# A change to a kernel

A Trainium2 kernel in Tile. Each change is traced through the code before it is run; then its result is given, and at the end why.

## The inputs

From the reference program:

~~~python
D_MODEL = 1024
BATCH = 1
SEQ = 1024
DEPTH = 1
N_MEM = 256
D_MIX = D_MODEL
ML_HEADS = 4
ML_DH = D_MIX // 2 // ML_HEADS
ML_W = ML_HEADS * ML_DH
ML_CHUNK = 64
CONV_W = 4
FX_HEADS = 8
FX_DH = (D_MIX - ML_W) // FX_HEADS
FX_W = FX_HEADS * FX_DH
Q_BLOCK = 128
X_HEADS = 4
X_DH = D_MODEL // X_HEADS
D_FF = 4 * D_MODEL
EPS = 1e-6
IN_SIZES = (2 * ML_W, ML_W, ML_W, ML_HEADS, ML_HEADS, FX_W, FX_W, FX_W, FX_HEADS)
IN_COLS = 4 * ML_W + 2 * ML_HEADS + 3 * FX_W + FX_HEADS
kernel_name = "hymba_mlstm_fox_hybrid"
_drawn_inputs = setup_inputs
def setup_inputs(seed: int = 0) -> dict:
    key = jax.random.key(seed)
    ks = jax.random.split(key, 24)
    f32 = jnp.float32
    def w(k, shape, fan_in):
        return jax.random.normal(k, shape, f32) * (fan_in ** -0.5)
    def gain(k, shape):
        return 1.0 + 0.1 * jax.random.normal(k, shape, f32)
    def small(k, shape):
        return 0.01 * jax.random.normal(k, shape, f32)
    return {
        "x": jax.random.normal(ks[0], (BATCH, SEQ, D_MODEL), f32),
        "mem": jax.random.normal(ks[1], (BATCH, N_MEM, D_MODEL), f32),
        "ln1": gain(ks[2], (DEPTH, D_MODEL)),
        "w_in": w(ks[3], (DEPTH, D_MODEL, IN_COLS), D_MODEL),
        "ml_conv_w": w(ks[4], (DEPTH, CONV_W, 2 * ML_W), CONV_W),
        "ml_conv_b": small(ks[5], (DEPTH, 2 * ML_W)),
        "ml_b_i": small(ks[6], (DEPTH, ML_HEADS)),
        "ml_b_f": 3.0 + 0.1 * jax.random.normal(ks[7], (DEPTH, ML_HEADS), f32),
        "ml_norm": gain(ks[8], (DEPTH, ML_W)),
        "fx_b_f": 3.0 + 0.1 * jax.random.normal(ks[9], (DEPTH, FX_HEADS), f32),
        "w_out": w(ks[10], (DEPTH, D_MIX, D_MODEL), D_MIX),
        "ln_x": gain(ks[11], (DEPTH, D_MODEL)),
        "ln_mem": gain(ks[12], (DEPTH, D_MODEL)),
        "w_xq": w(ks[13], (DEPTH, D_MODEL, D_MODEL), D_MODEL),
        "w_xkv": w(ks[14], (DEPTH, D_MODEL, 2 * D_MODEL), D_MODEL),
        "w_xo": w(ks[15], (DEPTH, D_MODEL, D_MODEL), D_MODEL),
        "ln2": gain(ks[16], (DEPTH, D_MODEL)),
        "w_ff1": w(ks[17], (DEPTH, D_MODEL, D_FF), D_MODEL),
        "w_ff2": w(ks[18], (DEPTH, D_FF, D_MODEL), D_FF),
        "ln_f": gain(ks[19], (D_MODEL,)),
    }
def setup_inputs(seed=0):
    import zlib
    import numpy as np
    out = dict(_drawn_inputs(seed))
    spreads = {}
    factors = {'ml_conv_b': 8.0,
     'ml_b_i': 64.0,
     'ml_b_f': 30.192,
     'fx_b_f': 31.696,
     'ln_x': 5.23,
     'ln_mem': 3.704}
    for name, (base, spread) in spreads.items():
        noise = np.random.default_rng([zlib.crc32(name.encode()), seed]).standard_normal(out[name].shape)
        drawn = base * np.exp(spread * noise) if base else spread * noise
        out[name] = __import__('jax').numpy.asarray(drawn.astype(out[name].dtype))
    for name, factor in factors.items():
        out[name] = (out[name] * factor).astype(out[name].dtype)
    return out
~~~

## The kernel

This version passes the check below. Parts that the changes do not touch are left out, as marked.

~~~python
from contextlib import ExitStack
import numpy as np
import concourse.bass as bass
import concourse.tile as tile
from concourse import mybir
from concourse._compat import with_exitstack
F32 = mybir.dt.float32
F32R = mybir.dt.float32r
AF = mybir.ActivationFunctionType
ALU = mybir.AluOpType
PSUM = bass.MemoryType.PSUM
DRAM = bass.MemoryType.DRAM
P = 128
T = 1024
TH = 512
D = 1024
KT = D // P
NM = 256
MLH = 4
FXH = 8
FXD = 64
XH = 4
# ... lines 23 to 34 left out
def hybrid_layer(ctx: ExitStack, tc: tile.TileContext, a: dict, out: bass.AP):
    nc = tc.nc
    v, s, g = nc.vector, nc.scalar, nc.gpsimd
    pool = ctx.enter_context(tc.tile_pool(name="sb", bufs=1))
    psum = ctx.enter_context(tc.tile_pool(name="ps", bufs=1, space=PSUM))
    dram = ctx.enter_context(tc.tile_pool(name="dr", bufs=1, space=DRAM))
# ... lines 41 to 44 left out
    def sb(tag, shape, bufs, dt=F32):
        return pool.tile(shape, dt, tag=tag, name=name(tag), bufs=bufs)
    def act(dt=F32R):
        return sb("act", [P, 8, TH], 7, dt)
    def quarters(dt=F32):
        t = act(dt).rearrange("p (i a) b -> p i (a b)", i=4)
        return [t[:, i] for i in range(4)]
    BUFS = dict(a=1, b=2, c=2, d=2, e=2, f=2, p=2, y=1)
    def w4(shape=(P, 1024), dt=F32):
        t = sb("w4", [P, 1024], 5, dt)[: shape[0]]
        return t.rearrange("p (a b) -> p a b", b=shape[2]) if len(shape) == 3 else t
    def z4():
        return sb("z4", [P, T + 3], 2)
    def w2(tag, n=512, dt=F32, p=P):
# ... lines 59 to 79 stand in the diff
    ones = const("ones", [P, 1])
    g.memset(ones, 1.0)
    ident = const("ident", [P, P])
    g.memset(ident, 1.0)
    g.affine_select(out=ident, in_=ident, pattern=[[-1, P]], compare_op=ALU.is_equal, fill=0.0, base=0, channel_multiplier=1)
# ... lines 85 to 90 left out
    half = const("half", [P, 8])
    g.memset(half, -0.5)
    vec = const("vec", [P, a["vec"].shape[1]])
    def split(hi, lo, src, scale=None):
        if scale is None:
            s.activation(hi, src, AF.Copy)
            return v.tensor_tensor(out=lo, in0=src, in1=hi.bitcast(F32), op=ALU.subtract)
        else:
            s.activation(hi, src, AF.Copy, scale=scale)
            return v.scalar_tensor_tensor(out=lo, in0=src, scalar=scale, in1=hi.bitcast(F32), op0=ALU.mult, op1=ALU.subtract)
    aid = [v]
    spare = {}
    def rotate(*tags):
        spare[tags] = spare.get(tags, -1) + 1
        return w2(tags[spare[tags] % len(tags)])
    def weights(src, n=1024):
        return weight_parts(weight_load(src, n))
    def weight_load(src, n=1024):
        raw = sb("wr", [P, 1024], 2)[:, :n]
        load(raw, src)
        return raw
    def weight_parts(raw):
        n = raw.shape[1]
        hi = sb("wh", [P, 1024], 3, F32R)[:, :n]
        lo = sb("wl", [P, 1024], 3, F32R)[:, :n]
        parts = 2 if aid[0] is g else 1
# ... lines 117 to 119 left out
        for i in range(parts):
            c = slice(i * n // parts, (i + 1) * n // parts)
            (v if i else aid[0]).tensor_tensor(out=lo[:, c], in0=raw[:, c], in1=hi[:, c].bitcast(F32), op=ALU.subtract)
        return hi, lo
    def mm3(ps, w, x, first, last, more=False):
        nc.tensor.matmul(ps, w[1], x[0], start=first, stop=False, skip_group_check=more)
        nc.tensor.matmul(ps, w[0], x[1], start=False, stop=False, skip_group_check=more)
        nc.tensor.matmul(ps, w[0], x[0], start=False, stop=last, skip_group_check=more)
# ... lines 128 to 137 stand in the diff
        v.tensor_scalar(out=t, in0=t, scalar1=-0.5, scalar2=1.5, op0=ALU.mult, op1=ALU.add)
        v.tensor_tensor(out=out_, in0=y, in1=t, op=ALU.mult)
    def spread(ps, cols, n):
        for t in range(n):
            nc.tensor.matmul(ps[:, t * P : (t + 1) * P], cols[:, t : t + 1].broadcast_to([P, P]), ident, start=True, stop=True)
# ... lines 143 to 145 left out
    def square_sum(acc, x, first, by=s, add=v):
        sq = acc if first else w2("c")[:, : x.shape[-1]]
        if by is s:
            s.activation(sq, x, AF.Square)
        else:
            by.tensor_tensor(out=sq, in0=x, in1=x, op=ALU.mult)
        if not first:
            add.tensor_tensor(out=acc, in0=sq, in1=acc, op=ALU.add)
    def rsqrt_row(acc, r, nt, parts=1, bank=None):
        bank = bank or ov_
        ps = bank()
        for t in range(nt):
            for e in range(parts):
                at = (e * nt + t) * P
                nc.tensor.matmul(ps[:, t : t + 1], acc[:, at : at + P], ones, start=e == 0, stop=e == parts - 1)
        rsqrt_cols(r, ps[:, :nt], 1.0 / D, nt)
        rb = bank()
        spread(rb, r, nt)
        return rb[:, : nt * P]
    row = const("row", [P, T])
    rcol = const("rcol", [P, 8])
    def proj(w, x, tiles, kn=KT, order=None, into=None):
        wv = both(w, lambda t: t.rearrange("p (k c) -> p k c", k=kn))
        for half, n in order or [(hf, n) for n in range(tiles) for hf in range(2)]:
            ps = mm() if into is None else into
            for k in range(kn):
                mm3(ps, both(wv, lambda t: t[:, k, n * P : (n + 1) * P]), both(x[half], lambda t: t[:, k]), k == 0, k == kn - 1)
            yield n, half, ps
    VEC = {}
    at = 0
    for n_, w_ in (("ln1", 8), ("ln_x", 8), ("ln_mem", 8), ("ln2", 8), ("ln_f", 8), ("conv_w", 32), ("conv_b", 8), ("ml_norm", 4), ("b_i", 1), ("b_f", 1)):
        VEC[n_] = at
        at += w_
# ... lines 179 to 202 stand in the diff
            mm3(ps[:, :NM], both(w, lambda t: t[:, k]), (hm[:, 0, k], hm[:, 1, k]), k == 0, k == KT - 1)
        lo = w2("p", NM)
        with tc.high_priority():
            v.tensor_tensor(out=lo, in0=ps[:, :NM], in1=row_m, op=ALU.mult)
        hi = w2("p", NM, F32R)
# ... lines 208 to 214 stand in the diff
            for k in range(KT):
                x = (hm[:, 0, k, t * P : (t + 1) * P], hm[:, 1, k, t * P : (t + 1) * P])
                mm3(ps, x, both(ws[k // 4], lambda z: z[:, k % 4]), k == 0, k == KT - 1)
            o = w2("p", dt=F32R).rearrange("p (e c) -> p e c", e=2)
            with tc.high_priority():
                split(o[:, 0], o[:, 1], ps, rcol_m[:, t : t + 1])
            load(vxd[hd, :, :, t], o.bitcast(F32))
    xa = act(F32)
# ... lines 223 to 288 stand in the diff
    for src, dst in ((slice(0, 4), 0), (slice(4, 16), 64)):
        n_ = src.stop - src.start
        split(wg[:, :, dst : dst + n_], wg[:, :, dst + 32 : dst + 32 + n_], wg_raw[:, :, src])
    lf, ii, e, q = (t[:GW] for t in quarters())
    for hf in range(2):
        ps = mm()
        for k in range(KT):
            for p_ in (1, 0):
                nc.tensor.matmul(ps, wg[:, k], h[hf][p_][:, k], start=k == 0 and p_ == 1, stop=k == KT - 1 and p_ == 0)
        sl = slice(hf * TH, hf * TH + TH)
        for dst, q0, b in ((ii, 0, "b_i"), (lf, 64, "b_f")):
# ... lines 300 to 306 stand in the diff
    poly = log1p_poly()
    v.tensor_scalar(out=q, in0=e, scalar1=poly[0], scalar2=poly[1], op0=ALU.mult, op1=ALU.add)
    v.tensor_tensor(out=q, in0=q, in1=e, op=ALU.mult)
    for c in poly[2:]:
        v.scalar_tensor_tensor(out=q, in0=q, scalar=c, in1=e, op0=ALU.add, op1=ALU.mult)
# ... lines 312 to 328 left out
    for dst, src in ((gcol, rel), (emc, top)):
        tps = ov_()
        for j in range(8):
            nc.tensor.transpose(tps[:, j * MLH : (j + 1) * MLH], src[0:MLH, j * P : (j + 1) * P], ident[:MLH, :MLH])
        s.activation(dst.rearrange("p a b -> p (a b)"), tps[:, : 8 * MLH], AF.Copy if dst is gcol else AF.Exp, scale=1.0 if dst is gcol else -1.0)
    decay = dram.tile([2, 2, GW, T], F32, name="decay")
    cut = (w4(dt=F32R)[:GW], w4(dt=F32R)[:GW])
    for sign in range(2):
# ... lines 337 to 411 stand in the diff
            cols = col("m", 8, 1)
            m0, self.m1, self.n, wc = (cols[:, i:j] for i, j in ((0, 1), (1, 2), (2, 3), (4, 8)))
            load(m0, rows[hd : hd + 1, TH - 1 : TH].broadcast_to([P, 1]))
            s.activation(wc, gcol[:, 0:4, hd], AF.Exp, bias=m0)
            v.tensor_scalar(out=wc, in0=wc, scalar1=float(P) ** -0.5, scalar2=None, op0=ALU.mult)
# ... lines 417 to 423 stand in the diff
            v.tensor_tensor(
                out=kw.rearrange("p (j c) -> p j c", j=4),
                in0=kt.rearrange("p (j c) -> p j c", j=4),
                in1=wc.rearrange("p (j o) -> p j o", o=1).broadcast_to([P, 4, P]),
                op=ALU.mult,
# ... lines 429 to 435 stand in the diff
            for j in range(4):
                nc.tensor.matmul(ps[:, 256:257], kw[:, j * P : (j + 1) * P], ones, start=j == 0, stop=j == 3, skip_group_check=True)
            c32 = w2("c", P)
            s.activation(c32, ps[:, P : 2 * P], AF.Copy)
            v.tensor_tensor(out=c32, in0=ps[:, 0:P], in1=c32, op=ALU.add)
            c2 = w2("y", 2 * P, F32R)
            self.c = c2[:, 0:P], c2[:, P:]
            v.tensor_copy(self.n, ps[:, 256:257])
            split(*self.c, c32)
        def carry(self):
            hd, q = self.hd, self.q
# ... lines 447 to 453 stand in the diff
            g.tensor_tensor(out=den, in0=q[0][:, TH:].bitcast(F32), in1=q[1][:, TH:].bitcast(F32), op=ALU.add)
            v.scalar_tensor_tensor(out=den, in0=den, scalar=self.n, in1=e, op0=ALU.mult, op1=ALU.mult)
            self.num1, self.den1 = num, den
        def half(self, hf):
# ... lines 458 to 470 stand in the diff
                s.activation(wt[:, c0:], nmb[:, c0:], AF.Exp, bias=gcol[:, j, hd : hd + 1])
                n_ = d0 * P + P - c0
                g.affine_select(out=wt[:, c0 : c0 + n_], in_=wt[:, c0 : c0 + n_], pattern=[[1, n_]], compare_op=ALU.is_ge, fill=0.0, base=c0 - d0 * P, channel_multiplier=-1)
                v.scalar_tensor_tensor(out=wt[:, c0:], in0=sp[:, c0:], scalar=float(P) ** -0.5, in1=wt[:, c0:], op0=ALU.mult, op1=ALU.mult)
                wh, wl = w2("d", dt=F32R), w2("e", dt=F32R)
# ... lines 476 to 482 left out
            if hf:
                nsb = self.num1
                v.tensor_tensor(out=nsb, in0=num, in1=nsb, op=ALU.add)
                s.activation(sq, nsb, AF.Square)
            else:
# ... lines 488 to 512 stand in the diff
                v.scalar_tensor_tensor(out=y, in0=og[:, hf * TH : hf * TH + TH], scalar=1.0, in1=y, op0=ALU.add, op1=ALU.mult)
                yh, yl = w2("y", dt=F32R), y.bitcast(F32R)
# ... lines 515 to 551 stand in the diff
                nc.tensor.matmul(sp[:, : c2 - c0], qs[:, it], kh[:, c0:c2], start=False, stop=c1 < wid)
                if c1 == wid:
# ... lines 554 to 591 stand in the diff
        for p_ in range(2):
            load(t[:, p_, : k1 - k0].bitcast(F32), mix[hf, p_, :, k0:k1])
        return [(t[:, 0, k], t[:, 1, k]) for k in range(k1 - k0)]
    def mix_tile(k, hf):
        t = w2("b", dt=F32R), w2("c", dt=F32R)
        for p_ in range(2):
            load(t[p_].bitcast(F32), mix[hf, p_, :, k])
        return t
    def out_proj(w_src, src, hf, sink):
        kn = len(src)
        per = w_src.shape[2] // (kn * P)
        for n in range(KT):
            if n % per == 0:
                w = both(weights(w_src[n // per], kn * per * P), lambda t: t.rearrange("p (k c) -> p k c", k=kn))
            at_ = n % per * P
# ... lines 607 to 609 left out
            sink(n, hf, ps)
            yield
    def half_sink(n, hf, ps):
        t = rotate("p", "a")
        load(t, a["x"][:, n, hf * TH : hf * TH + TH])
# ... lines 615 to 699 stand in the diff
        hi, lo = act(), act()
        acc = w2("b")
        def full_sink(n, hf, ps):
            t = rotate("p", "d", "e")
            load(t, x1d[hf, :, n])
            v.tensor_tensor(out=t, in0=ps, in1=t, op=ALU.add)
            done = load(x1d[hf, :, n], t)
# ... lines 707 to 713 left out
    def cross_head(hd, hf, oh, ol):
# ... lines 715 to 727 left out
        pts = [(w2("d", dt=F32R), w2("e", dt=F32R)) for _ in range(2)]
# ... lines 729 to 731 left out
        for i in range(4):
            sp = sps[i // 2]
# ... lines 734 to 747 left out
        for kk in range(2):
            n = 2 * hd + kk
            ov = ov_()
            for m in range(2):
                mm3(ov, both(vx_parts, lambda z: z[:, m, kk * P : (kk + 1) * P]), pts[m], m == 0, m == 1)
            split(oh[:, n], ol[:, n], ov)
    os_ = []
    for hf in range(2):
        oh, ol = act(), act()
        for hd in range(XH):
# ... lines 758 to 764 stand in the diff
        y = ys[hf]
        acc = w2("b")
        for n in range(KT):
            for _, _, ps in proj(weights(a["w_xo"][n]), os_, 1, order=[(hf, 0)]):
                t = rotate("p", "y", "a")
                load(t, x1d[hf, :, n])
                v.tensor_tensor(out=y[n], in0=ps, in1=t, op=ALU.add)
                square_sum(acc, y[n], n == 0)
            load(x2d[:, n // 2, n % 2, hf], y[n])
        if hf == 0:
            rbs.append(rsqrt_row(acc, col("r", 4), 4))
    NB = 8
# ... lines 777 to 786 stand in the diff
        t = act()
        return t[:, 0:4], t[:, 4:8]
    H = {c: h_tile() for c in ("11", "21")}
    def raw_pair(p_, n0, n1):
        raws = [sb("wr", [P, 1024], 2) if p_ % 2 else z4()[:, :1024] for _ in range(2)]
        for raw, n in zip(raws, (n0, n1)):
# ... lines 793 to 797 left out
    def left_up(p_, group):
# ... lines 799 to 802 left out
        hi, lo = (sb(t, [P, 1024], 3, F32R) for t in ("wh", "wl"))
# ... lines 804 to 816 left out
    raws = {}
# ... lines 818 to 821 left out
    for p_ in range(2, NP - 2):
# ... lines 823 to 826 left out
    for at, (p_, i) in enumerate(jobs):
# ... lines 828 to 834 left out
    def cut_h(c, hf, ks=range(4)):
# ... lines 836 to 848 left out
    parts = [[ys[hf][4 * i + k] for k in range(4)] for i in range(2) for hf in range(2)]
# ... lines 850 to 870 left out
    class Pair:
# ... lines 872 to 874 left out
        def add(self, out_, ps, x):
            v.tensor_tensor(out=out_, in0=ps, in1=x, op=ALU.add)
        def run(self, i, l):
            r = H[RIGHTS[i]]
            at_ = {1: "a", 2: "a", 5: "c", 3: "c", 6: "b", 7: "b", 4: "b"}[i]
# ... lines 880 to 909 left out
    def put(dst, x):
        hi = rotate("d", "e").bitcast(F32R)
# ... lines 912 to 917 left out
        to = lambda c: [right[b][ORDER.index(c), :, p_, k] for p_ in range(2)]
# ... lines 919 to 939 left out
    for at, (p_, i) in enumerate(jobs):
# ... lines 941 to 951 left out
    after = [None]
    def left(src):
        q = sb("wr", [P, 1024], 2)
        after[0] = load(q, src)
        q = q.rearrange("p (q c) -> p q c", q=4)
        q21, q11, q12, q22 = (q[:, i] for i in range(4))
        sums = z4()[:, :1024].rearrange("p (q c) -> p q c", q=4)
# ... lines 959 to 963 left out
        hs, ls = (sb(t, [P, 1024], 3, F32R).rearrange("p (q c) -> p q c", q=4) for t in ("wh", "wl"))
# ... lines 965 to 979 left out
    steps = [(b, m) for b in range(NB - 1) for m in range(4)]
# ... lines 981 to 989 left out
        for i, hf in ((0, 1), (1, 0)):
            g.tensor_tensor(out=x[:, i, hf], in0=x[:, i, hf], in1=x[:, 1, 1], op=op)
    for at, (b, m) in enumerate(steps):
# ... lines 993 to 1026 left out
    def finish(acc, hf, c0, wid, parts):
        rb = rsqrt_row(acc, col("r", wid // P), wid // P, parts, bank)
        at_ = slice(hf * TH + c0, hf * TH + c0 + wid)
# ... lines 1030 to 1035 left out
    for hf, c0, c1, order in ((0, 0, TH, range(KT)), (1, 0, 256, range(KT)), (1, 256, TH, (6, 7, 4, 5, 2, 3, 0, 1))):
        wid = c1 - c0
        parts = 1 if wid == TH else 2
        acc = w2("b")
# ... lines 1040 to 1059 left out
def _layout(i):
# ... lines 1061 to 1063 left out
    w_in = f("w_in")[0]
# ... lines 1065 to 1068 left out
    quarters = lambda w: np.ascontiguousarray(w.reshape(2, 2, 128, -1, 2, 128)[[0, 0, 1, 1], :, :, :, [1, 0, 0, 1]].transpose(3, 2, 0, 1, 4)).reshape(-1, 128, 1024)
    pad = lambda x: np.pad(x, (0, 128 - x.size))[:, None]
    vec = np.concatenate(
        [vc(f(n).reshape(-1)) for n in ("ln1", "ln_x", "ln_mem", "ln2", "ln_f")]
        + [f("ml_conv_w")[0].reshape(4, 8, 128).transpose(2, 1, 0).reshape(128, 32)]
        + [vc(f("ml_conv_b")[0]), vc(f("ml_norm")[0]), pad(f("ml_b_i")[0]), pad(np.concatenate([f("ml_b_f")[0], f("fx_b_f")[0]]))],
        axis=1,
    )
# ... lines 1077 to 1107 left out
~~~

## The check

Each version is built for the chip and then run in the instruction-level simulator with its race detector on. The run must end, and the outputs must be finite and agree with the reference within bounds. A version can fail by a data race, a semaphore race, a deadlock, NaN or inf, wrong values, a read of memory that it has not written, or a refusal by the build. The simulator fills memory that was never written with NaN and refuses most reads of bytes that still belong to an earlier tile. Tile gives a tile its slot at its first write; tiles of one tag take their slots in the order in which the code first writes them, while other ready work may be reordered; a deadlock over slots is found when the kernel is built.

## Change 1, to the kernel above

~~~diff
--- before.py
+++ after.py
@@ -59,21 +59,22 @@
         return sb("r_" + tag, [P, 512], BUFS[tag], dt)[:p, :n]
     def col(tag, n=1, bufs=3):
         return sb("c_" + tag, [P, 8], bufs)[:, :n]
-    PBUFS = dict(sc=3, mm=1, m2=1, tp=2, ov=1)
+    PBUFS = dict(mm=2, sc=1, fs=2, tp=1, fo=1, ov=1)
     def ps_tile(tag):
         return psum.tile([P, 512], F32, tag=tag, name=name(tag), bufs=PBUFS[tag])
+    banks = dict(mm=["mm"], sc=["sc"], tp=["tp"])
+    turn = {}
+    def in_turn(use):
+        turn[use] = turn.get(use, -1) + 1
+        return ps_tile(banks[use][turn[use] % len(banks[use])])
     def sc():
-        return ps_tile("sc")
+        return in_turn("sc")
     def tp():
-        return ps_tile("tp")
+        return in_turn("tp")
     def ov_():
         return ps_tile("ov")
-    turn = [0]
-    banks = ["mm", "tp", "m2", "tp"]
     def mm():
-        tag = banks[turn[0] % len(banks)]
-        turn[0] += 1
-        return ps_tile(tag)
+        return in_turn("mm")
     def const(n, shape, dt=F32):
         return pool.tile(shape, dt, tag=n, name=n, bufs=1)
     load = nc.sync.dma_start
@@ -128,10 +129,14 @@
     def both(pair, f):
         return f(pair[0]), f(pair[1])
     def rsqrt_cols(out_, sums, scale, n):
+        for _ in rsqrt_steps(out_, sums, scale, n):
+            pass
+    def rsqrt_steps(out_, sums, scale, n):
         var = col("var", n)
         v.tensor_scalar(out=var, in0=sums, scalar1=scale, scalar2=EPS, op0=ALU.mult, op1=ALU.add)
         y = col("y", n)
         g.tensor_tensor(out=y, in0=var, in1=half[:, :n], op=ALU.pow)
+        yield
         t = col("t", n)
         v.tensor_tensor(out=t, in0=y, in1=y, op=ALU.mult)
         v.tensor_tensor(out=t, in0=t, in1=var, op=ALU.mult)
@@ -179,24 +184,23 @@
     load(vec, a["vec"])
     kxd = dram.tile([XH, P, 2, 2, NM], F32, name="kxd")
     vxd = dram.tile([XH, P, 2, 2, NM], F32, name="vxd")
-    hmd = dram.tile([P, 2, KT, NM], F32, name="hmd")
     row_m = const("row_m", [P, NM])
     rcol_m = const("rcol_m", [P, 2])
+    hm = act().rearrange("p a b -> p (a b)").rearrange("p (e k c) -> p e k c", e=2, k=KT)
     def mem_prepare():
         acc = w2("b")
+        raws = []
         for i in range(KT // 2):
-            raw = w2("f")
-            load(raw.rearrange("p (k c) -> p k c", k=2), a["mem"][:, 2 * i : 2 * i + 2])
-            square_sum(acc, raw, i == 0)
-            hi = w2("p", dt=F32R)
+            raws.append(w2("fe"[i % 2]))
+            load(raws[i].rearrange("p (k c) -> p k c", k=2), a["mem"][:, 2 * i : 2 * i + 2])
+        for i, raw in enumerate(raws):
             for e in range(2):
                 c = slice(e * NM, e * NM + NM)
-                gain = vec[:, VEC["ln_mem"] + 2 * i + e :][:, 0:1]
-                split(hi[:, c], raw[:, c].bitcast(F32R), raw[:, c], gain)
-            for p_, t in enumerate((hi.bitcast(F32), raw)):
-                load(hmd[:, p_, 2 * i : 2 * i + 2], t.rearrange("p (k c) -> p k c", k=2))
-        s.activation(row_m, rsqrt_row(acc, rcol_m, 2, 2), AF.Copy)
-    def mem_keys(hm, n):
+                k = 2 * i + e
+                split(hm[:, 0, k], hm[:, 1, k], raw[:, c], vec[:, VEC["ln_mem"] + k :][:, 0:1])
+            square_sum(acc, raw, i == 0)
+        return acc
+    def mem_keys(n):
         w = both(weights(a["w_xk"][n]), lambda t: t.rearrange("p (k c) -> p k c", k=KT))
         ps = mm()
         for k in range(KT):
@@ -208,7 +212,7 @@
         split(hi, lo.bitcast(F32R), lo)
         load(kxd[n // 2, :, 0, n % 2], hi.bitcast(F32))
         load(kxd[n // 2, :, 1, n % 2], lo)
-    def mem_values(hm, hd):
+    def mem_values(hd):
         ws = [both(weights(a["w_xv"][hd, i]), lambda t: t.rearrange("p (k c) -> p k c", k=4)) for i in range(2)]
         for t in range(2):
             ps = mm()[:, :NM]
@@ -223,66 +227,54 @@
     xb = act(F32)
     xs = [[t[:, k] for k in range(KT)] for t in (xa, xb)]
     h = [(act(), act()), (act(), act())]
-    mlqk = dram.tile([MLH, P, 4, T], F32, name="mlqk")
-    ogd = dram.tile([MLH, P, T], F32, name="ogd")
+    accs = [w2("d"), w2("d")]
+    def load_x(hf, k):
+        load(xs[hf][k], a["x"][:, k, hf * TH : hf * TH + TH])
+    def norm_x(hf):
+        rb = rsqrt_row(accs[hf], col("r", 4), 4)
+        sl = slice(hf * TH, hf * TH + TH)
+        s.activation(row[:, sl], rb, AF.Copy)
+        for k in range(KT):
+            v.scalar_tensor_tensor(out=xs[hf][k], in0=xs[hf][k], scalar=vec[:, VEC["ln1"] + k :][:, 0:1], in1=row[:, sl], op0=ALU.mult, op1=ALU.mult)
+            split(h[hf][0][:, k], h[hf][1][:, k], xs[hf][k])
+    acc_m = mem_prepare()
+    for n in range(8):
+        mem_keys(n)
+        if n == 0:
+            s.activation(row_m, rsqrt_row(acc_m, rcol_m, 2, 2), AF.Copy)
+        for k in (2 * n, 2 * n + 1):
+            load_x(*divmod(k, KT))
+            square_sum(accs[k // KT], xs[k // KT][k % KT], k % KT == 0, add=g)
+        if n == 4:
+            norm_x(0)
+    wg_raw = z4()[:, : KT * 16].rearrange("p (k c) -> p k c", k=KT)
+    load(wg_raw, a["w_gate"])
+    for n in range(XH):
+        mem_values(n)
+        if n == 0:
+            norm_x(1)
     mvd = dram.tile([MLH, P, 8, 2 * P], F32, name="mvd")
     fvd = dram.tile([FXH, P, 8, 2 * FXD], F32, name="fvd")
     fqk = dram.tile([2, 2, 4, P, T], F32, name="fqk")
     def values_sink(dst, n, dim):
         def sink(t, c, ps):
-            o = rotate("b", "a", "d", "e", "f").bitcast(F32R).rearrange("p (h e c) -> p h e c", h=n, e=2)
-            split(o[:, :, 0], o[:, :, 1], ps.rearrange("p (h c) -> p h c", h=n), rcol[:, t : t + 1])
+            o = rotate("b", "d", "e", "f").bitcast(F32R).rearrange("p (h e c) -> p h e c", h=n, e=2)
+            split(o[:, :, 0], o[:, :, 1], ps.rearrange("p (h c) -> p h c", h=n))
             load(dst[n * c : n * c + n, :, t].rearrange("h p c -> p h c"), o.bitcast(F32).rearrange("p h e c -> p h (e c)"))
         return sink
     mv_sink = values_sink(mvd, 2, P)
     fv_sink = values_sink(fvd, 4, FXD)
-    def load_x(hf, i):
-        for k in range(4 * i, 4 * i + 4):
-            load(xs[hf][k], a["x"][:, k, hf * TH : hf * TH + TH])
-    def load_x(hf, k):
-        load(xs[hf][k], a["x"][:, k, hf * TH : hf * TH + TH])
-    raws = [sb("wr", [P, 1024], 2) for _ in range(2)]
-    for k in range(KT):
-        if k % 2 == 0:
-            c = slice(k % 4 * 256, k % 4 * 256 + 512)
-            load(raws[k // 4][:, c], a["w_mv"][0, k // 4, :, c])
-        load_x(0, k)
-    for k in range(KT):
-        load_x(1, k)
-    wg_raw = z4()[:, : KT * 16].rearrange("p (k c) -> p k c", k=KT)
-    load(wg_raw, a["w_gate"])
-    ws = [(sb("wh", [P, 1024], 3, F32R), sb("wl", [P, 1024], 3, F32R)) for _ in range(2)]
-    tiles = [[ps_tile(t)[:, 0:256] for t in ts] for ts in (("mm", "tp", "m2", "tp"), ("sc", "sc", "sc", "mm"))]
-    accs = [w2("b") for _ in range(2)]
-    def cut_x(hf, k):
-        split(h[hf][0][:, k], h[hf][1][:, k], xs[hf][k], vec[:, VEC["ln1"] + k :][:, 0:1])
-    def first_values(hf, k, t):
-        w = both(ws[k // 4], lambda z: z[:, k % 4 * 256 : k % 4 * 256 + 256])
-        mm3(tiles[hf][t], both(h[hf], lambda z: z[:, k, t * P : (t + 1) * P]), w, k == 0, k == KT - 1)
-    def factors(hf):
-        s.activation(row[:, hf * TH : hf * TH + TH], rsqrt_row(accs[hf], rcol[:, 4 * hf : 4 * hf + 4], 4), AF.Copy)
-    for k in range(KT):
-        c = slice(k % 4 * 256, k % 4 * 256 + 256)
-        s.activation(ws[k // 4][0][:, c], raws[k // 4][:, c], AF.Copy)
-        (g if k % 2 == 0 and k else v).tensor_tensor(out=ws[k // 4][1][:, c], in0=raws[k // 4][:, c], in1=ws[k // 4][0][:, c].bitcast(F32), op=ALU.subtract)
-        cut_x(0, k)
-        square_sum(accs[0], xs[0][k], k == 0, g if k % 2 else s)
-        for t in range(4):
-            first_values(0, k, t)
-    factors(0)
-    for k in range(KT):
-        cut_x(1, k)
-    for t in range(4):
-        mv_sink(t, 0, tiles[0][t])
-    for ts in ((0, 1, 2), (3,)):
-        for k in range(KT):
-            for t in ts:
-                first_values(1, k, t)
-    for k in range(KT):
-        square_sum(accs[1], xs[1][k], k == 0)
-    factors(1)
-    for t in range(4, 8):
-        mv_sink(t, 0, tiles[1][t - 4])
+    def token_major(w_src, sink, c):
+        ws = [both(weights(w_src[c, i]), lambda t: t.rearrange("p (k c) -> p k c", k=4)) for i in range(2)]
+        for t in range(8):
+            hf, tt = divmod(t, 4)
+            ps = mm()[:, 0:256]
+            for k in range(KT):
+                x = both(h[hf], lambda z: z[:, k, tt * P : (tt + 1) * P])
+                mm3(ps, x, both(ws[k // 4], lambda z: z[:, k % 4]), k == 0, k == KT - 1)
+            sink(t, c, ps)
+            if t % 2:
+                yield
     GW = 12
     wg = w4((P, KT, P), F32R)
     g.memset(wg.bitcast(F32), 0.0)
@@ -300,7 +292,6 @@
             t = w2("c", p=GW)
             s.activation(t, ps[q0 + 32 : q0 + 32 + GW], AF.Copy)
             v.tensor_tensor(out=t, in0=ps[q0 : q0 + GW], in1=t, op=ALU.add)
-            v.tensor_tensor(out=t, in0=t, in1=row[:GW, sl], op=ALU.mult)
             v.tensor_scalar(out=dst[:, sl], in0=t, scalar1=vec[0:GW, VEC[b] : VEC[b] + 1], scalar2=None, op0=ALU.add)
     s.activation(e, lf, AF.Abs)
     s.activation(e, e, AF.Exp, scale=-1.0)
@@ -337,75 +328,67 @@
         split(cut[0], cut[1], cum, 1.0 - 2.0 * sign)
         for p_ in range(2):
             load(decay[sign, p_], cut[p_].bitcast(F32))
-    def token_major(w_src, sink, cs=(0, 1)):
-        for c in cs:
-            ws = [both(weights(w_src[c, i]), lambda t: t.rearrange("p (k c) -> p k c", k=4)) for i in range(2)]
-            for t in range(8):
-                hf, tt = divmod(t, 4)
-                ps = mm()[:, 0:256]
-                for k in range(KT):
-                    x = both(h[hf], lambda z: z[:, k, tt * P : (tt + 1) * P])
-                    mm3(ps, x, both(ws[k // 4], lambda z: z[:, k % 4]), k == 0, k == KT - 1)
-                sink(t, c, ps)
+    def some(steps, n):
+        for _ in range(n):
+            if next(steps, 0) == 0:
+                return
+    def merged(*threads):
+        done = [0] * len(threads)
+        while any(done[i] < n for i, (_, n) in enumerate(threads)):
+            i = min((i for i in range(len(threads)) if done[i] < threads[i][1]), key=lambda i: (done[i] + 0.5) / threads[i][1])
+            done[i] += 1
+            if next(threads[i][0], 0) == 0:
+                done[i] = threads[i][1]
+            else:
+                yield
     def conv_silu(n, dst):
         w = weights(a["w_in"][n])
         z = z4()
         g.memset(z[:, 0:3], 0.0)
         for _, hf, ps in proj(w, h, 1):
-            v.tensor_tensor(out=z[:, 3 + hf * TH : 3 + hf * TH + TH], in0=ps, in1=row[:, hf * TH : hf * TH + TH], op=ALU.mult)
+            s.activation(z[:, 3 + hf * TH : 3 + hf * TH + TH], ps, AF.Copy)
+            if hf == 0:
+                yield
         y = z4()[:, :T]
         cw = VEC["conv_w"] + 4 * n
-        v.tensor_scalar(out=y, in0=z[:, 0:T], scalar1=vec[:, cw : cw + 1], scalar2=vec[:, VEC["conv_b"] + n : VEC["conv_b"] + n + 1], op0=ALU.mult, op1=ALU.add)
+        s.activation(y, z[:, 0:T], AF.Identity, scale=vec[:, cw : cw + 1], bias=vec[:, VEC["conv_b"] + n : VEC["conv_b"] + n + 1])
         for j in range(1, 4):
             v.scalar_tensor_tensor(out=y, in0=z[:, j : j + T], scalar=vec[:, cw + j : cw + j + 1], in1=y, op0=ALU.mult, op1=ALU.add)
         t = z[:, 0:T]
         s.activation(t, y, AF.Tanh, scale=0.5)
         v.scalar_tensor_tensor(out=y, in0=t, scalar=1.0, in1=y, op0=ALU.add, op1=ALU.mult)
-        hi, lo = w4(dt=F32R), w4(dt=F32R)
-        split(hi, lo, y, 0.5)
-        load(dst[:, 0], hi.bitcast(F32))
-        load(dst[:, 1], lo.bitcast(F32))
+        split(*dst(), y, 0.5)
+        yield
     def fx_project(which, n):
         w = weights(a["w_in"][12 + 4 * which + n])
         for _, hf, ps in proj(w, h, 1):
-            lo = w2("p")
-            v.scalar_tensor_tensor(out=lo, in0=ps, scalar=1.0 if which else FXD ** -0.5, in1=row[:, hf * TH : hf * TH + TH], op0=ALU.mult, op1=ALU.mult)
-            hi = w2("p", dt=F32R)
-            split(hi, lo.bitcast(F32R), lo)
+            hi, lo = w2("p", dt=F32R), w2("p", dt=F32R)
+            split(hi, lo, ps, None if which else FXD ** -0.5)
             load(fqk[which, 0, n, :, hf * TH : hf * TH + TH], hi.bitcast(F32))
-            load(fqk[which, 1, n, :, hf * TH : hf * TH + TH], lo)
-    def ml_gate(hd):
-        og = w4()
-        for _, hf, ps in proj(weights(a["w_in"][8 + hd]), h, 1):
-            o = og[:, hf * TH : hf * TH + TH]
-            v.tensor_tensor(out=o, in0=ps, in1=row[:, hf * TH : hf * TH + TH], op=ALU.mult)
-            s.activation(o, o, AF.Tanh, scale=0.5)
-        load(ogd[hd], og)
-    token_major(a["w_mv"], mv_sink, (1,))
-    token_major(a["w_fv"], fv_sink)
-    mem_prepare()
-    for hd in range(MLH):
-        conv_silu(hd, mlqk[hd, :, 0:2])
-        fx_project(0, hd)
-        fx_project(1, hd)
-        conv_silu(MLH + hd, mlqk[hd, :, 2:4])
-        ml_gate(hd)
+            load(fqk[which, 1, n, :, hf * TH : hf * TH + TH], lo.bitcast(F32))
+            yield
     mix = dram.tile([2, 2, P, KT, TH], F32, name="mix")
     class Head:
         def __init__(self, hd):
             self.hd = hd
+            self.qk = []
+        def room(self, i):
+            if not self.qk:
+                self.qk += quarters(F32R)
+                self.q, self.k = self.qk[:2], self.qk[2:]
+            return (self.q, self.k)[i]
+        def gate(self):
+            self.og = w4()
+            for _, hf, ps in proj(weights(a["w_in"][8 + self.hd]), h, 1):
+                s.activation(self.og[:, hf * TH : hf * TH + TH], ps, AF.Tanh, scale=0.5)
+                yield
         def load(self):
             hd = self.hd
-            t = act()
-            for i in range(4):
-                load(t[:, 2 * i : 2 * i + 2].rearrange("p a b -> p (a b)").bitcast(F32), mlqk[hd, :, i])
-            qk = [t[:, 2 * i : 2 * i + 2].rearrange("p a b -> p (a b)") for i in range(4)]
-            self.q, self.k = qk[:2], qk[2:]
-            mv = [sb(t, [P, 1024], 3, F32R) for t in ("wh", "wl")]
+            mv = [w4(dt=F32R) for _ in range(2)]
             for i in range(2):
                 load(mv[i].bitcast(F32), mvd[hd, :, 4 * i : 4 * i + 4].rearrange("p t c -> p (t c)"))
             self.mv = [mv[j // 4][:, j % 4 * 256 : j % 4 * 256 + 256] for j in range(8)]
-            self.dens, self.sqs = col("dens", 8), col("sqs", 8)
+            self.dens, self.sqs = col("dens", 8, 2), col("sqs", 8, 2)
             self.nums = []
         def state(self):
             hd, k = self.hd, self.k
@@ -417,7 +400,8 @@
             v.tensor_scalar(out=self.m1, in0=m0, scalar1=-1.0, scalar2=None, op0=ALU.mult)
             kf = w2("c")
             g.tensor_tensor(out=kf, in0=k[0][:, :TH].bitcast(F32), in1=k[1][:, :TH].bitcast(F32), op=ALU.add)
-            kt = mm()
+            yield
+            kt = sc()
             for j in range(4):
                 nc.tensor.transpose(kt[:, j * P : (j + 1) * P], kf[:, j * P : (j + 1) * P], ident)
             kw = w2("c")
@@ -429,7 +413,8 @@
             )
             kh, kl = w2("d", dt=F32R), w2("e", dt=F32R)
             split(kh, kl, kw)
-            ps = mm()
+            yield
+            ps = sc()
             for j in range(4):
                 for t in (kl, kh):
                     nc.tensor.matmul(ps[:, 0:256], t[:, j * P : (j + 1) * P], self.mv[j], start=j == 0 and t is kl, stop=j == 3 and t is kh)
@@ -447,7 +432,8 @@
             e = w2("c")
             load(e, rows[hd : hd + 1, TH:].broadcast_to([P, TH]))
             s.activation(e, e, AF.Exp, bias=self.m1)
-            ps = mm()
+            yield
+            ps = sc()
             mm3(ps, self.c, both(q, lambda t: t[:, TH:]), True, True)
             num, den = w2("f"), w2("b")
             v.tensor_tensor(out=num, in0=ps, in1=e, op=ALU.mult)
@@ -458,13 +444,13 @@
             hd, q, k = self.hd, self.q, self.k
             nmb = w2("a")
             load(nmb, rows[hd : hd + 1, hf * TH : hf * TH + TH].broadcast_to([P, TH]))
-            num = ps_tile("mm")
+            num = ov_()
             acc = self.den1 if hf else w2("b")
             last = 4 * hf + 3
             for j in range(4 * hf, last + 1):
                 d0 = j - 4 * hf
                 c0 = min(d0 * P, 256)
-                sp = ps_tile("m2")
+                sp = sc()
                 ks = both(k, lambda z: z[:, j * P : (j + 1) * P])
                 mm3(sp[:, c0:], ks, both(q, lambda z: z[:, hf * TH + c0 : hf * TH + TH]), True, True)
                 wt = acc if j == 0 else w2("c")
@@ -488,25 +474,25 @@
                 nsb = w2("f")
                 s.activation(nsb, num, AF.Copy)
                 s.activation(sq, num, AF.Square)
-            ps = ps_tile("m2")
+            ps = sc()
             sum_cols(ps[:, 0:4], acc, 4)
             sum_cols(ps[:, 4:8], sq, 4)
             s.activation(self.dens[:, 4 * hf : 4 * hf + 4], ps[:, 0:4], AF.Abs)
             v.tensor_copy(self.sqs[:, 4 * hf : 4 * hf + 4], ps[:, 4:8])
             self.nums.append(nsb)
         def close(self):
-            hd, dens, sqs, fac = self.hd, self.dens, self.sqs, col("fac", 8)
-            og = w4()
-            load(og, ogd[hd])
+            hd, dens, sqs, fac = self.hd, self.dens, self.sqs, col("fac", 8, 2)
+            og = self.og
             v.tensor_tensor(out=dens, in0=dens, in1=emc[:, :, hd], op=ALU.max)
-            rd = col("rd", 8)
+            rd = col("rd", 8, 2)
             v.reciprocal(rd, dens)
             v.tensor_tensor(out=sqs, in0=sqs, in1=rd, op=ALU.mult)
             v.tensor_tensor(out=sqs, in0=sqs, in1=rd, op=ALU.mult)
-            rsqrt_cols(fac, sqs, 1.0 / P, 8)
+            yield from rsqrt_steps(fac, sqs, 1.0 / P, 8)
             v.tensor_tensor(out=fac, in0=fac, in1=rd, op=ALU.mult)
+            yield
             for hf in range(2):
-                fb = mm()
+                fb = sc()
                 spread(fb, fac[:, 4 * hf : 4 * hf + 4], 4)
                 y = self.nums[hf]
                 v.scalar_tensor_tensor(out=y, in0=y, scalar=vec[:, VEC["ml_norm"] + hd : VEC["ml_norm"] + hd + 1], in1=fb, op0=ALU.mult, op1=ALU.mult)
@@ -515,37 +501,36 @@
                 split(yh, yl, y, 0.5)
                 load(mix[hf, 0, :, hd], yh.bitcast(F32))
                 load(mix[hf, 1, :, hd], yl.bitcast(F32))
-    stacks = []
-    for _ in range(2):
-        t = act().rearrange("p a b -> p (a b)").rearrange("p (i c) -> p i c", i=4)
-        g.memset(t[0:FXD, 2:4].bitcast(F32), 0.0)
-        g.memset(t[32:34, 2].bitcast(F32), 1.0)
-        g.memset(t[0:2, 3].bitcast(F32), 1.0)
-        stacks.append(t)
-    def fx_load(hd):
+                yield
+    HQ = 256
+    groups = [(hd, i) for hd in range(FXH) for i in range(T // HQ)]
+    def fx_start():
+        global_ = {}
+        hs = act().rearrange("p a b -> p (a b)").rearrange("p (i c) -> p i c", i=4)
+        g.memset(hs[0:FXD, 2:4].bitcast(F32), 0.0)
+        g.memset(hs[32:34, 2].bitcast(F32), 1.0)
+        g.memset(hs[0:2, 3].bitcast(F32), 1.0)
+        pts = act(F32).rearrange("p a b -> p (a b)").rearrange("p (i d c) -> p i d c", i=2, d=2)
+        return hs, [pts[:, i] for i in range(2)]
+    def fx_load(hs, hd):
         n, e = divmod(hd, 2)
-        hs = stacks[hd % 2]
         rng = slice(e * FXD, e * FXD + FXD)
         lo_, up = slice(0, FXD), slice(FXD, P)
         for rows_, i, which, part in ((lo_, 0, 0, 0), (up, 0, 0, 1), (lo_, 1, 1, 0), (up, 1, 1, 0), (up, 2, 0, 0), (up, 3, 1, 1)):
             load(hs[rows_, i].bitcast(F32), fqk[which, part, n, rng, :])
         for at_, i, sign in ((0, 2, 0), (32, 3, 1)):
             load(hs[at_ : at_ + 2, i].bitcast(F32), decay[sign, :, MLH + hd, :])
-    fvs = {}
     def fv_load(hd):
-        fvs[hd] = w4((P, 8, P), F32R)
-        load(fvs[hd].bitcast(F32), fvd[hd])
-    def fx_scores(hd, hf):
-        pt = act(F32).rearrange("p a b -> p (a b)").rearrange("p (i c) -> p i c", i=4)
-        return pt, fx_score_tiles(hd, hf, pt)
-    def fx_score_tiles(hd, hf, pt):
-        qs, kh, qs2, kl = (stacks[hd % 2][:, i] for i in range(4))
-        for d in range(4):
-            i = 4 * hf + d
-            wid = (i + 1) * P
-            it = slice(i * P, (i + 1) * P)
+        t = w4((P, 8, P), F32R)
+        load(t.bitcast(F32), fvd[hd])
+        return t
+    def fx_scores(hs, i, pt):
+        qs, kh, qs2, kl = (hs[:, j] for j in range(4))
+        for d in range(2):
+            wid = (2 * i + d + 1) * P
+            it = slice(wid - P, wid)
             mxs, dens, rden = col("mx", 2), col("den", 2), col("rden")
-            parts = [(c0, min(c0 + 512, wid), sc()) for c0 in range(0, wid, 512)]
+            parts = [(c0, min(c0 + 512, wid), ps_tile("fs")) for c0 in range(0, wid, 512)]
             for e, (c0, c1, sp) in enumerate(parts):
                 c2 = max(c1, c0 + 256)
                 nc.tensor.matmul(sp[:, : c2 - c0], qs2[:, it], kl[:, c0:c2], start=True, stop=False)
@@ -554,38 +539,65 @@
                     nc.tensor.matmul(sp[:, c1 - c0 - P : c1 - c0], identb, causal, start=False, stop=True)
                 v.tensor_reduce(out=mxs[:, e : e + 1], in_=sp[:, : c1 - c0], axis=mybir.AxisListType.X, op=ALU.max, negate=True)
             mx, den = mxs[:, 0:1], dens[:, 0:1]
-            if hf:
+            if len(parts) == 2:
                 v.tensor_tensor(out=mx, in0=mx, in1=mxs[:, 1:2], op=ALU.min)
             for e, (c0, c1, sp) in enumerate(parts):
                 s.activation(pt[:, d, c0:c1], sp[:, : c1 - c0], AF.Exp, bias=mx, accum_out=dens[:, e : e + 1])
-            if hf:
+            if len(parts) == 2:
                 v.tensor_tensor(out=den, in0=den, in1=dens[:, 1:2], op=ALU.add)
             v.reciprocal(rden, den)
             g.tensor_scalar(out=pt[:, d, :wid], in0=pt[:, d, :wid], scalar1=rden, scalar2=1.0, op0=ALU.mult, op1=ALU.mult)
             yield
-    def fx_values(hd, hf, pt, om):
-        rng = slice(hd % 2 * FXD, hd % 2 * FXD + FXD)
-        last = 4 * hf + 3
-        ov = ov_()
-        for j in range(last + 1):
-            d0 = max(0, j - 4 * hf)
-            c0 = min(d0 * P, 256)
+    cuts_room = ["w4", "wh", "w4", "wl"]
+    def fx_values(i, pt, fv, ov):
+        for m in range(i + 1):
             ps = tp()
-            for d in range(d0, 4):
-                nc.tensor.transpose(ps[:, d * P : (d + 1) * P], pt[:, d, j * P : (j + 1) * P], ident)
-            p2 = w4(dt=F32R)
+            places = [(j, d) for j in range(2) for d in range(2) if m < i or d >= j]
+            for j, d in places:
+                at_ = (2 * j + d) * P
+                nc.tensor.transpose(ps[:, at_ : at_ + P], pt[:, d, (2 * m + j) * P : (2 * m + j + 1) * P], ident)
+            tag = cuts_room[0]
+            cuts_room.append(cuts_room.pop(0))
+            p2 = sb(tag, [P, 1024], 5 if tag == "w4" else 3, F32R)
             ph, pl = p2[:, :TH], p2[:, TH:]
-            if d0 == 3:
-                g.memset(ph[:, 256:384].bitcast(F32), 0.0)
-                g.memset(pl[:, 256:384].bitcast(F32), 0.0)
-            split(ph[:, d0 * P :], pl[:, d0 * P :], ps[:, d0 * P :])
-            vt = fvs[hd][:, j]
-            nc.tensor.matmul(ov[:, c0:], vt, pl[:, c0:], start=j == 0, stop=False)
-            nc.tensor.matmul(ov[:, c0:], vt, ph[:, c0:], start=False, stop=j == last)
+            if m == i:
+                for t in (ph, pl):
+                    g.memset(t[:, 256:384].bitcast(F32), 0.0)
+            for c in (slice(0, TH),) if m < i else (slice(0, 256), slice(384, TH)):
+                split(ph[:, c], pl[:, c], ps[:, c])
+            for j in range(2):
+                vt = fv[:, 2 * m + j]
+                c = slice(j * 256, j * 256 + 256)
+                nc.tensor.matmul(ov, vt, pl[:, c], start=m == 0 and j == 0, stop=False, skip_group_check=True)
+                nc.tensor.matmul(ov, vt, ph[:, c], start=False, stop=m == i and j == 1, skip_group_check=True)
             yield
-        t = w2("p")
-        s.activation(t[0:FXD], ov[FXD:], AF.Copy)
-        v.tensor_tensor(out=om[rng, hf * TH : hf * TH + TH], in0=ov[0:FXD], in1=t[0:FXD], op=ALU.add)
+    def fx_close(hd, hf, ov):
+        n, e = divmod(hd, 2)
+        rng = slice(e * FXD, e * FXD + FXD)
+        o, hi = w2("p"), w2("p", dt=F32R)
+        s.activation(o[0:FXD], ov[FXD:], AF.Copy)
+        v.tensor_tensor(out=o[0:FXD], in0=ov[0:FXD], in1=o[0:FXD], op=ALU.add)
+        split(hi[0:FXD], o[0:FXD].bitcast(F32R), o[0:FXD])
+        load(mix[hf, 0, rng, MLH + n], hi[0:FXD].bitcast(F32))
+        load(mix[hf, 1, rng, MLH + n], o[0:FXD])
+    def fox():
+        hs, pts = fx_start()
+        fx_load(hs, 0)
+        fv = fv_load(0)
+        yield from fx_scores(hs, 0, pts[0])
+        for at, (hd, i) in enumerate(groups):
+            if i == 3 and hd + 1 < FXH:
+                fx_load(hs, hd + 1)
+            if i % 2 == 0:
+                ov = ps_tile("fo")
+            threads = [(fx_values(i, pts[at % 2], fv, ov[:, i % 2 * HQ :][:, :HQ]), i + 1)]
+            if at + 1 < len(groups):
+                threads.append((fx_scores(hs, groups[at + 1][1], pts[(at + 1) % 2]), 2))
+            yield from merged(*threads)
+            if i % 2:
+                fx_close(hd, i // 2, ov)
+            if i == 3 and hd + 1 < FXH:
+                fv = fv_load(hd + 1)
     x1d = dram.tile([2, P, KT, TH], F32, name="x1d")
     def mix_load(k0, k1, hf):
         t = act().rearrange("p (e k) c -> p e k c", e=2)
@@ -615,85 +627,49 @@
         with tc.high_priority():
             v.tensor_tensor(out=t, in0=ps, in1=t, op=ALU.add)
         load(x1d[hf, :, n], t)
-    banks[:] = ["mm", "m2"]
-    fx_load(0)
-    fv_load(0)
-    fx_load(1)
-    fv_load(1)
     heads = [Head(hd) for hd in range(MLH)]
-    def first_half(hd):
-        heads[hd].load()
-        heads[hd].state()
-        yield
-        yield from heads[hd].half(0)
-    def second_half(hd):
-        heads[hd].carry()
-        yield
-        yield from heads[hd].half(1)
-        yield
-        heads[hd].close()
-    def memory():
-        hm = act().rearrange("p a b -> p (a b)").rearrange("p (e k c) -> p e k c", e=2, k=KT)
-        load(hm.bitcast(F32), hmd)
-        for n in range(8):
-            mem_keys(hm, n)
-            yield
-        for n in range(XH):
-            mem_values(hm, n)
-            yield
+    for c in range(2):
+        some(token_major(a["w_mv"], mv_sink, c), 9)
+    some(token_major(a["w_fv"], fv_sink, 0), 9)
+    for i in range(2):
+        some(fx_project(i, 0), 9)
+    heads[0].load()
     def first_out():
         for hf in range(2):
             src = mix_load(0, MLH, hf) + [mix_tile(k, hf) for k in range(MLH, MLH + KX)]
             yield from out_proj(a["w_out_a"], src, hf, half_sink)
-    mem_steps, out_steps = memory(), first_out()
-    def some(steps, n):
-        for _ in range(n):
-            if next(steps, 0) == 0:
-                return
-    def merged(*threads):
-        done = [0] * len(threads)
-        while any(done[i] < n for i, (_, n) in enumerate(threads)):
-            i = min((i for i in range(len(threads)) if done[i] < threads[i][1]), key=lambda i: (done[i] + 0.5) / threads[i][1])
-            done[i] += 1
-            if next(threads[i][0], 0) == 0:
-                done[i] = threads[i][1]
-    def fx_group(hd, hf, pt, om):
-        yield from fx_values(hd, hf, pt, om)
-        if hd % 2:
-            o = om[:, hf * TH : hf * TH + TH]
-            hi, lo = w2("y", dt=F32R), o.bitcast(F32R)
-            split(hi, lo, o)
-            load(mix[hf, 0, :, MLH + hd // 2], hi.bitcast(F32))
-            load(mix[hf, 1, :, MLH + hd // 2], lo.bitcast(F32))
-    SIDE = "AB.AB.AB.AB....."
-    groups = [(hd, hf) for hd in range(FXH) for hf in range(2)]
-    pt, steps = fx_scores(*groups[0])
-    some(steps, 9)
-    ml = 0
-    for at, (hd, hf) in enumerate(groups):
-        if hd % 2 == 0 and hf == 0:
-            om = z4()[:, :T]
-        threads = [(fx_group(hd, hf, pt, om), 9 if hf else 5)]
-        if at + 1 < len(groups):
-            pt, steps = fx_scores(*groups[at + 1])
-            threads.append((steps, 5))
-        if SIDE[at] in "AB":
-            threads.append(((first_half if SIDE[at] == "A" else second_half)(ml), 7))
-            ml += SIDE[at] == "B"
-        elif at < 11:
-            threads.append((mem_steps, 3))
-        else:
-            if at == 11:
-                threads.append((mem_steps, 4))
-            threads.append((out_steps, 2))
-        merged(*threads)
-        if hf and hd + 2 < FXH:
-            fx_load(hd + 2)
-            fv_load(hd + 2)
-    some(out_steps, 99)
-    aid[0] = v
-    banks[:] = ["mm", "tp", "m2", "tp"]
+    def both_halves(hd):
+        yield from heads[hd].state()
+        yield
+        yield from heads[hd].half(0)
+        yield from heads[hd].carry()
+        yield
+        yield from heads[hd].half(1)
+        if hd + 1 < MLH:
+            heads[hd + 1].load()
+    fox_steps = fox()
+    beside = [fx_project(0, 1), token_major(a["w_fv"], fv_sink, 1), fx_project(1, 2), fx_project(1, 3)]
+    after_ = [fx_project(1, 1), fx_project(0, 2), fx_project(0, 3), iter(())]
+    QUOTA = [(15, 6), (22, 7), (15, 6), (15, 14)]
+    def chained(*threads):
+        for t in threads:
+            yield from t
+    for hd in range(MLH):
+        hd_ = heads[hd]
+        first_ = chained(conv_silu(MLH + hd, lambda: hd_.room(1)), beside[hd], conv_silu(hd, lambda: hd_.room(0)))
+        threads = [(first_, 9 if hd == 1 else 7), (fox_steps, QUOTA[hd][0])]
+        if hd:
+            threads.append((heads[hd - 1].close(), 6))
+        for _ in merged(*threads):
+            pass
+        for _ in merged((chained(hd_.gate(), after_[hd]), 5 if hd < 3 else 3), (both_halves(hd), 16), (fox_steps, QUOTA[hd][1])):
+            pass
+    for _ in merged((heads[3].close(), 6), (fox_steps, 8)):
+        pass
+    for _ in merged((first_out(), 17), (fox_steps, 200)):
+        pass
     mix_fx = [mix_load(MLH + KX, KT, hf) for hf in range(2)]
+    banks.update(mm=["mm", "fs", "mm", "fo"], sc=["sc", "fs", "fs"], tp=["tp", "fo"])
     h2 = []
     mix_done = []
     for hf in range(2):
@@ -758,7 +734,6 @@
             cross_head(hd, hf, oh, ol)
         os_.append((oh, ol))
     x2d = dram.tile([P, KT // 2, 2, 2, TH], F32, name="x2d")
-    banks[:] = ["mm", "tp", "m2", "tp"]
     room = [t[:, c : c + TH] for t in (w4() for _ in range(5)) for c in (0, TH)] + [w2(t) for t in ("d", "e", "f") * 2]
     ys, rbs = [room[4:12], room[12:] + room[:4]], []
     for hf in range(2):
@@ -777,10 +752,10 @@
     ORDER = ("11", "t1", "t3", "t2", "21", "t4", "22")
     right = [dram.tile([7, P, 2, 2, TH], F32, name=f"right{b}") for b in range(NB - 1)]
     plain = dram.tile([4, P, 2, 2, TH], F32, name="plain")
-    cycle = ("sc", "mm", "tp", "sc", "m2", "tp", "sc", "ov")
+    cycle = ("sc", "mm", "tp", "fs", "mm", "fo", "fs", "ov")
     def bank():
-        turn[0] += 1
-        return ps_tile(cycle[turn[0] % 8])
+        turn["bank"] = turn.get("bank", 0) + 1
+        return ps_tile(cycle[turn["bank"] % 8])
     def sub(out_, x, y, by=v):
         by.tensor_tensor(out=out_, in0=x, in1=y, op=ALU.subtract)
     def h_tile():
~~~

### Trace

1. The diff, hunk by hunk.
   - PSUM tags become mm=2, sc=1, fs=2, tp=1, fo=1, ov=1. `in_turn` replaces the list `banks` and the counter `turn`.
   - `rsqrt_cols` becomes a driver over the generator `rsqrt_steps`.
   - `hmd` goes. `hm` is an `act` tile, filled in `mem_prepare`, which now returns `acc`. `mem_keys(n)` and `mem_values(hd)` lose a parameter.
   - The opening is rewritten: `accs` from tag d, `norm_x`, and a loop of `mem_keys` with x loads. `h` now holds normalised x.
   - The gates, conv, `fx_project` and the value sinks drop the `row`/`rcol` factor. `Head` keeps q, k and og in SBUF, with mv in `w4`.
   - `Head.state`, `carry` and `close` gain yields and use `sc()`. `half` keeps `num` in ov.
   - Fox uses 256-row groups, one stack `hs`, two `pts` halves, tag fs for scores and fo for the output, and cuts rotating over w4/wh/wl.
   - The driver uses `merged` as a generator with `QUOTA`. The later `banks` and `bank` cycle follow the new tags.

2. PSUM total: 2+1+2+1+1+1 = 8 tiles of [P, 512] F32, which is 2 KiB each, and the Trainium skill's PSUM page gives 8 banks of 2 KiB per partition. Does any use need more than its tag holds? Scores with wid > 512 take two fs tiles (e = 0, 1), both read by `AF.Exp` before the next d. `state` finishes reading `kt` in the `kw` multiply before `ps = sc()` is written. `half` holds `num` in ov while only sc turns over. The counts hold.

3. The fo tile: `ov` spans groups i = 0 and 1, columns 0:256 and 256:512. Does `start=m == 0 and j == 0` in the second group damage the first? The PSUM page says `first_mm` clears bits over the bank and not data. The first group's sum is already complete (`stop=m == i and j == 1`), and nothing adds to it afterwards. Its data stays until `fx_close`.

4. Fox values at m == i: places are (0,0), (0,1), (1,1), so columns 0, 128 and 384 of `ps` are written. The splits read 0:256 and 384:512, and 256:384 of ph and pl is memset. No unwritten PSUM is read. `pt[:, d]` is written up to (2i+d+1)·128, and the skipped place (1,0) is exactly the one beyond that. For wid = 128, c2 = 256, and keys 0:256 of `kh` exist.

5. `act` slots (7): the opening holds hm, xa, xb and four h = 7. After that, hm, xa and xb are dead before `quarters()` for the gates. The main loop has four h, hs, pts and one head's qk = 7, and the next head's `room` comes after `half(1)` of the previous one, while `close` reads only nums. `w4` (5): mv 2, og 1, fv 1, p2 1 = 5. `heads[hd + 1].load()` follows the last use of the old mv, and the next og follows the old `close`. Both totals fit exactly.

6. Generator quotas: can a limit in `merged` cut work off? `first_` gives 2+2+2 = 6 against 7, and 2+4+2 = 8 against 9 at hd == 1. The gate chain gives 4 against 5, and 2 against 3 at the last head. `close` gives 4 against 6. Each reaches exhaustion, so the code after its last yield runs. The yields inside `half` stand in left-out lines, so the 16 of `both_halves` is not counted fully.

7. Fox steps: 2 for the first scores, then 18 per head and 16 for the last, 144 in all. Ends of heads are at 20, 38, 56, 74, 92, 110, 128, 144. The quotas give 21+29+21+29+8 = 108 before `first_out`. In the last merge the keys are 0.5/17 = 0.0294 against (n+0.5)/200, so fox takes six more steps, to 114, and head 5 is closed before the first mix read. Its value is not read early for the column pairs 0 to 2.

8. The new opening, with its small tags. `accs` are two d tiles (d=2), the memory `acc` is b, and four raws alternate f, e (two each). All fit. `acc_m = mem_prepare()` writes hm entirely: k = 2i+e for i = 0..3 covers 0..7 in both parts, so the matmuls of `mem_keys` read written bytes.

9. The other operand of `mem_keys` is `row_m`. Who writes it before its first read? Formerly `mem_prepare` ended with `s.activation(row_m, rsqrt_row(acc, rcol_m, 2, 2), AF.Copy)`, ahead of every `mem_keys` call. That line is removed and now stands inside the loop:
   `for n in range(8): mem_keys(n)` and then `if n == 0: s.activation(row_m, rsqrt_row(acc_m, rcol_m, 2, 2), AF.Copy)`.

10. Trip n = 0 by hand. `mem_keys` contains no yield, so the call issues its instructions at once: weights, 8 `mm3` into `mm()`, then `v.tensor_tensor(out=lo, in0=ps[:, :NM], in1=row_m, op=ALU.mult)`. At this point `row_m` is only `const("row_m", [P, NM])`, a tile with no write. The activation that fills it is traced after the read. Could reordering rescue it? Dependencies come from the traced order, so the later write is a write after a read and is ordered behind it, if anything. Trips n = 1 to 7 read the written factor; `mem_values` reads `rcol_m` after it is written. Trip 0 alone reads 128 × 256 F32 that nothing wrote.

11. Consequence of trip 0: those bytes would be NaN in the simulator, and, if the read were let through, `lo`, `hi` and then `kxd[0, :, :, 0]` would carry them into cross attention. The read comes before any NaN in an output.

12. Weighing. The checked slots, PSUM flags and quotas close where printed. The unordered factor in step 10 happens on every schedule and is the earliest fault: the first `mem_keys` reads `row_m` before it exists. The forecast is a refused read of never-written memory, with NaN as the next nearest name for the same fault.

Verdict before the run: it reads memory that it has not written, or goes out of bounds (chance of passing: 3 in 100).

### Result

The version read memory that it had not written, or went out of bounds.

~~~text
RuntimeError: Attempt to read data for sbuf tensor row_m_83 (id: 13) accessed memory that's uninitialized
~~~

## Trying a fix

Steps 9 and 10 found this fault. The message names `row_m_83` (id: 13), the `[P, NM]` tile that `mem_keys(0)` multiplies with before the activation under `if n == 0:` fills it. The repair traces that activation before the first `mem_keys` call and keeps `mem_prepare` returning `acc`.

~~~diff
--- before.py
+++ after.py
@@ -240,7 +240,7 @@
     acc_m = mem_prepare()
     for n in range(8):
-        mem_keys(n)
         if n == 0:
             s.activation(row_m, rsqrt_row(acc_m, rcol_m, 2, 2), AF.Copy)
+        mem_keys(n)
         for k in (2 * n, 2 * n + 1):
             load_x(*divmod(k, KT))
~~~

All eight key tiles now read a factor that an earlier traced write fills, and `rcol_m` is still ready for `mem_values`. In PSUM `rsqrt_row` takes only the single ov tile, twice in turn, while `acc_m` is complete, and its `col` tiles are the same as before, so no slot count rises. The remaining risk is a second fault hidden by the early stop: the f tiles of the value sinks beside `close`, or the left-out lines of the interleaved heads. The printed counts make a pass likely. Chance of passing: 88 in 100.

The patched version passed the check.

The run confirms that the read of unwritten `row_m` is gone and that no second fault stops the check; the patched version was not run on a chip. The patch cures the fault and leaves the rest of the change in place. It moves the trip 0 key matmuls behind the memory row sums in the traced order; as they do not depend on those sums, Tile may still reorder them when they are ready. The same activation just before the loop would serve as well.

## Why change 1 failed

The rule is that dependencies follow the traced order: a write traced after a read can only be ordered behind it, and `const("row_m", [P, NM])` writes nothing. Before the change, the same activation stood at the end of `mem_prepare`, ahead of every `mem_keys` call.

A chip would be harmed too (not run): by the code, trip 0 would scale its keys by leftover bytes and store them in `kxd[0, :, 0, 0]` and `kxd[0, :, 1, 0]`.

The trace in hindsight. Step 10 decided it, after step 9 had found the moved writer. Step 5 words one thing too widely: `close` also reads `self.og`, `self.dens` and `self.sqs`, and only its not reading q and k matters for the `act` slots. Recounted: 8 PSUM tiles, 7 `act` and 5 `w4` tiles, 144 fox steps with 108 before `first_out` and six more to 114.

Step 7 rests on a guess: closing head 5 is enough for the first mix read only if `KX` is at most 3, and `KX` stands in left-out lines. Step 6 left the 16 of `both_halves` open for the same kind of reason. The patched version keeps both, so its pass settles these doubts for the simulator only.

To carry over. When a change moves the write of a tile, for instance out of a preparation function into a consumer's loop, check that the write is still traced before the first read of it, trip 0 included.
